# A change to a kernel

A Trainium2 kernel in Tile. Each change is traced through the code before it is run; then its result is given, and at the end why.

## The inputs

From the reference program:

~~~python
D_MODEL = 1024
BATCH = 1
SEQ = 512
DEPTH = 2
CHUNK = 64
POOL_WIDTH = D_MODEL // 2
POOL_WINDOWS = (2, 4, 8, 16)
N_POOL_GROUPS = len(POOL_WINDOWS)
POOL_GROUP = POOL_WIDTH // N_POOL_GROUPS
ATTN_WIDTH = D_MODEL - POOL_WIDTH
HEAD_DIM = 64
N_HEADS = ATTN_WIDTH // HEAD_DIM
ROPE_DIM = HEAD_DIM // 4
ROPE_THETA = 500000.0
IDX_HEADS = 8
IDX_DIM = 64
IDX_ROPE_DIM = IDX_DIM // 4
TOPK_MAX = 256
Q_BLOCK = 64
D_FF = 4 * D_MODEL
EPS = 1e-6
SPLITS = (POOL_WIDTH, ATTN_WIDTH, ATTN_WIDTH, ATTN_WIDTH, IDX_HEADS * IDX_DIM, IDX_DIM, IDX_HEADS)
IN_WIDTH = sum(SPLITS)
SPLIT_POINTS = tuple(int(v) for v in np.cumsum(SPLITS)[:-1])
kernel_name = "hymba_pool_dsa_sandwich_trunk"
_drawn_inputs = setup_inputs
def setup_inputs(seed: int = 0) -> dict:
    key = jax.random.key(seed)
    ks = jax.random.split(key, 12)
    f32 = jnp.float32
    def gain(k):
        return 1.0 + 0.02 * jax.random.normal(k, (DEPTH, D_MODEL), f32)
    x = jax.random.normal(ks[0], (BATCH, SEQ, D_MODEL), f32)
    positions = jnp.broadcast_to(jnp.arange(SEQ, dtype=jnp.int32)[None, :], (BATCH, SEQ)).astype(jnp.int32)
    return {
        "x": x,
        "positions": positions,
        "g_pre_mix": gain(ks[1]),
        "w_in": jax.random.normal(ks[2], (DEPTH, D_MODEL, IN_WIDTH), f32) * D_MODEL ** -0.5,
        "w_pool": jax.random.normal(ks[3], (DEPTH, N_POOL_GROUPS, POOL_GROUP, POOL_GROUP), f32) * POOL_GROUP ** -0.5,
        "pool_scale": 1.0 + 0.02 * jax.random.normal(ks[4], (DEPTH, POOL_WIDTH), f32),
        "w_out": jax.random.normal(ks[5], (DEPTH, D_MODEL, D_MODEL), f32) * D_MODEL ** -0.5,
        "g_post_mix": gain(ks[6]),
        "g_pre_ffn": gain(ks[7]),
        "w_ff1": jax.random.normal(ks[8], (DEPTH, D_MODEL, D_FF), f32) * D_MODEL ** -0.5,
        "w_ff2": jax.random.normal(ks[9], (DEPTH, D_FF, D_MODEL), f32) * D_FF ** -0.5,
        "g_post_ffn": gain(ks[10]),
    }
def setup_inputs(seed=0):
    import zlib
    import numpy as np
    out = dict(_drawn_inputs(seed))
    spreads = {}
    factors = {'pool_scale': 9.402,
     'g_pre_ffn': 2.922,
     'g_post_ffn': 9.391,
     'g_pre_mix': 2.849,
     'g_post_mix': 3.01}
    for name, (base, spread) in spreads.items():
        noise = np.random.default_rng([zlib.crc32(name.encode()), seed]).standard_normal(out[name].shape)
        drawn = base * np.exp(spread * noise) if base else spread * noise
        out[name] = __import__('jax').numpy.asarray(drawn.astype(out[name].dtype))
    for name, factor in factors.items():
        out[name] = (out[name] * factor).astype(out[name].dtype)
    return out
~~~

## The kernel

This version passes the check below. Parts that the changes do not touch are left out, as marked.

~~~python
import math
from contextlib import ExitStack
import numpy as np
import concourse.bass as bass
import concourse.tile as tile
from concourse import mybir
from concourse.masks import make_identity
from concourse._compat import with_exitstack
F32 = mybir.dt.float32
F32R = mybir.dt.float32r
I32 = mybir.dt.int32
AF = mybir.ActivationFunctionType
OP = mybir.AluOpType
P = 128
S = 512
NT = S // P
D = 1024
KC = D // P
# ... lines 19 to 23 left out
TOPK = 128
EPS = 1e-6
ROPE_THETA = 500000.0
WINDOWS = (2, 4, 8, 16)
IDX_W = 584
WMAX = 584
# ... lines 30 to 35 stand in the diff
def mod_2pi_pieces(value, bits, count):
    out, rest = [], value
    for _ in range(count):
        if rest == 0.0:
            out.append(0.0)
            continue
        e = math.floor(math.log2(abs(rest))) - bits + 1
        piece = round(rest / 2.0 ** e) * 2.0 ** e
        out.append(piece)
        rest -= piece
    return out
def two_pi_exact():
    from fractions import Fraction
    return 2 * Fraction(314159265358979323846264338327950288419716939937510, 10 ** 50)
def centred_pieces(power, bits, count):
    from fractions import Fraction
    tp = two_pi_exact()
    if power is None:
        rest = tp
    else:
        v = Fraction(2 ** power)
        rest = v - round(v / tp) * tp
    out = []
    for _ in range(count):
        f = abs(float(rest))
        e = math.floor(math.log2(f)) - bits + 1
        unit = Fraction(2) ** e
        piece = round(rest / unit) * unit
# ... lines 64 to 72 stand in the diff
        self.n_load = self.n_split = 0
        self.raw = {}
        self.split_engine = lambda i: "pool"
    def add(self, src, r0, nrows, c0, ncols):
        ids = []
        for r in range(r0, r0 + nrows, 2 * P):
            k = len(self.loads)
            n = min(2, (r0 + nrows - r) // P)
            self.loads.append((src, r, n, c0, ncols))
            for j in range(n):
                ids.append(len(self.chunks))
                self.chunks.append((k, j, ncols))
        return ids
    def start(self):
        for _ in range(NRAW):
            self._load()
        for _ in range(NWS):
            self._split()
    def _load(self):
        if self.n_load >= len(self.loads):
            return
        src, r, n, c0, ncols = self.loads[self.n_load]
# ... lines 95 to 108 stand in the diff
        raw = self.raw[k][:, j, :n]
# ... lines 110 to 117 stand in the diff
    def get(self, i):
        assert i < self.n_split, (i, self.n_split)
        return self.tiles[i]
    def done(self):
        self._split()
@with_exitstack
# ... lines 124 to 144 stand in the diff
        return t4p.tile([P, 1024], F32R, name=name, tag="t4")
# ... lines 146 to 161 stand in the diff
        p["idx"] = ws.add(w_in[l], 0, D, OFF_I, IDX_W)
        p["k"] = ws.add(w_in[l], 0, D, OFF_K, 512)
# ... lines 164 to 175 stand in the diff
                p["ff1", b] = ws.add(w_ff1[l], 0, D, 512 * b, 512)
            for hf in range(2):
                p["ff2", g, hf] = ws.add(w_ff2[l], 1024 * g, 1024, 512 * hf, 512)
        plan.append(p)
    gains = {}
# ... lines 181 to 187 stand in the diff
    identf = cst.tile([P, P], F32, name="identf")
    make_identity(nc, identf)
    ident = cst.tile([P, P], F32R, name="ident")
    dve.tensor_copy(ident, identf)
    neg_half = cst.tile([P, 1], F32, name="neg_half")
    pool.memset(neg_half, -0.5)
    recip = cst.tile([P, 16], F32, name="recip")
# ... lines 195 to 208 stand in the diff
        invt = cst.tile([P, 1, 8], F32, name="invt")
        for j in range(8):
            pool.memset(invt[:, 0, j:j + 1], float(inv[j]))
        shp = [P, NT, 8]
        buf = t4p.tile([P, 8, NT, 8], F32, name="ropebuf", tag="t4")
        ang, m1, m2, nn, tv, a2, a3, a4 = [buf[:, i] for i in range(8)]
        dve.tensor_tensor(ang, posf.to_broadcast(shp), invt.to_broadcast(shp), op=OP.mult)
        def nearest(dst, src, e):
            magic = 1.5 * 2.0 ** (23 + e)
            dve.tensor_scalar(dst, src, magic, None, op0=OP.add)
            dve.tensor_scalar(dst, dst, magic, None, op0=OP.subtract)
        def madd(acc, src, c):
            dve.scalar_tensor_tensor(acc, src, c, acc, op0=OP.mult, op1=OP.add)
        nearest(m1, ang, 21)
        dve.tensor_tensor(tv, ang, m1, op=OP.subtract)
        nearest(m2, tv, 11)
        dve.tensor_tensor(tv, tv, m2, op=OP.subtract)
        dve.tensor_scalar(m1, m1, 2.0 ** -21, None, op0=OP.mult)
        dve.tensor_scalar(m2, m2, 2.0 ** -11, None, op0=OP.mult)
# ... lines 228 to 232 left out
        dve.tensor_scalar(nn, tv, 1.0 / (2.0 * math.pi), None, op0=OP.mult)
# ... lines 234 to 241 left out
        dve.scalar_tensor_tensor(a3, a2, -1.0, a2, op0=OP.mult, op1=OP.max)
        dve.tensor_scalar(a4, a3, -1.0, math.pi / 2.0, op0=OP.mult, op1=OP.add)
        for hf in range(2):
            act.activation(sinT[:, :, 8 * hf:8 * hf + 8], a2, AF.Sin)
            act.activation(cosT[:, :, 8 * hf:8 * hf + 8], a4, AF.Sin)
    rope_tables()
    def rstd_of(parts):
        r = small(4, "rstd")
        if len(parts) == 2:
            dve.tensor_tensor(r[:, 0:1], parts[0], parts[1], op=OP.add)
# ... lines 252 to 254 left out
        dve.tensor_scalar(r[:, 1:2], s, 1.0 / D, EPS, op0=OP.mult, op1=OP.add)
        pool.tensor_tensor(r[:, 2:3], r[:, 1:2], neg_half, op=OP.pow)
        return r[:, 2:3]
    def pre_norm(t, gain):
        big = t8("h").bitcast(F32)
        h = big[:, 0:D]
        ss = small(1, "ss")
        act.activation(big[:, D:2 * D], xs[t], AF.Square, accum_out=ss)
        rs = rstd_of([ss])
        for hf in range(2):
            c = slice(512 * hf, 512 * hf + 512)
            dve.scalar_tensor_tensor(h[:, c], xs[t][:, c], rs, gain[:, c], op0=OP.mult, op1=OP.mult)
            ps = pm("hT")
            for j in range(4):
                pe.transpose(ps[:, j * P:(j + 1) * P], h[:, (4 * hf + j) * P:(4 * hf + j + 1) * P], identf)
            pv = ps.rearrange("p (a b) -> p a b", a=4)
            hi = A[:, 0, 4 * hf:4 * hf + 4, t * P:(t + 1) * P]
            act.activation(hi, pv, AF.Copy)
            dve.tensor_tensor(A[:, 1, 4 * hf:4 * hf + 4, t * P:(t + 1) * P], pv, hi.bitcast(F32),
                              op=OP.subtract)
    def post_norm(t, halves, gain):
        big = t8("pn").bitcast(F32)
        ss = small(2, "ss2")
        for hf in range(2):
            act.activation(big[:, 512 * hf:512 * hf + 512], halves[hf], AF.Square,
                           accum_out=ss[:, hf:hf + 1])
        rs = rstd_of([ss[:, 0:1], ss[:, 1:2]])
        for hf in range(2):
            c = slice(512 * hf, 512 * hf + 512)
            dve.scalar_tensor_tensor(big[:, c], halves[hf], rs, gain[:, c], op0=OP.mult, op1=OP.mult)
            dve.tensor_tensor(xs[t][:, c], xs[t][:, c], big[:, c], op=OP.add)
    PASSES = ((0, 0), (0, 1), (1, 0))
    def mm3(ps, lhs, rhs, first, last):
        for i, (a, b) in enumerate(PASSES):
            pe.matmul(ps, lhs(a), rhs(b), start=first and i == 0, stop=last and i == 2)
    def tok(t):
        return slice(t * P, (t + 1) * P)
    def rope(row, t, heads):
        v = row.rearrange("p (h d) -> p h d", d=HD)[:, :, 0:16]
        tmp = t2("rt")[:, :heads * 32].rearrange("p (a h d) -> p a h d", a=2, h=heads)
        shp = [P, heads, 16]
        dve.tensor_tensor(tmp[:, 0], v, cosT[:, t:t + 1, :].to_broadcast(shp), op=OP.mult)
        dve.tensor_tensor(tmp[:, 1], v, sinT[:, t:t + 1, :].to_broadcast(shp), op=OP.mult)
        dve.tensor_tensor(v[:, :, 0:8], tmp[:, 0, :, 0:8], tmp[:, 1, :, 8:16], op=OP.subtract)
        dve.tensor_tensor(v[:, :, 8:16], tmp[:, 0, :, 8:16], tmp[:, 1, :, 0:8], op=OP.add)
    def heads_stacked(dst_hl, row, heads):
        r = row.rearrange("p (h o d) -> p h o d", o=1, d=HD)
        act.activation(dst_hl[:, :, 0:1], r, AF.Copy)
        dve.tensor_tensor(dst_hl[:, :, 1:2], r, dst_hl[:, :, 0:1].bitcast(F32), op=OP.subtract)
    def heads_doubled(dst, row, heads):
        r = row.rearrange("p (h o d) -> p h o d", o=1, d=HD).to_broadcast([P, heads, 2, HD])
        act.activation(dst[:, 0], r, AF.Copy)
        dve.tensor_tensor(dst[:, 1], r, dst[:, 0].bitcast(F32), op=OP.subtract)
    def transposed(dst, srcs, eng):
        ps = pm("tr", F32R)
        n = len(srcs)
        for j, s_ in enumerate(srcs):
            pe.transpose(ps[:, j * P:(j + 1) * P], s_, ident)
        pv = ps[:, :n * P].rearrange("p (a b) -> p a b", a=n)
        if eng == "act":
            act.activation(dst, pv, AF.Copy)
        else:
            dve.tensor_copy(dst, pv)
    def fl(ap):
        return ap.rearrange("p a b -> p (a b)")
    for t in range(NT):
        pre_norm(t, gains["pre_mix", 0])
    for l in range(DEPTH):
# ... lines 323 to 332 stand in the diff
        work, iqS = {}, {}
        score = {}
        for t in range(NT):
            n = P * (t + 1)
            banks = [psg.tile([P, 512], F32, name="pi", tag="pg")[:, :292] for _ in range(2)]
            for kc in range(KC):
                w = ws.get(p["idx"][kc])
                for hf in range(2):
                    mm3(banks[hf], lambda a: A[:, a, kc, tok(t)],
                        lambda b: w[:, b, 292 * hf:292 * hf + 292], kc == 0, kc == KC - 1)
                if t == NT - 1:
                    ws.done()
            row = t2("irow")
            act.activation(row[:, 0:292], banks[0], AF.Copy)
            act.activation(row[:, 292:576], banks[1][:, 0:284], AF.Copy)
            iw = small(8, "iw")
            act.activation(iw, banks[1][:, 284:292], AF.Copy, scale=float(np.float32(8 ** -0.5)))
            rope(row[:, :576], t, 9)
            hl = t4("ihl")
            hs = hl[:, :].rearrange("p (h a d) -> p h a d", h=8, a=2)
            heads_stacked(hs, row[:, 0:512], 8)
            ikh = t4("ikh")[:, 0:256].rearrange("p (a h o d) -> p a h o d", a=2, h=1, o=2)
            heads_doubled(ikh, row[:, 512:576], 1)
            iq = t4("iqS").rearrange("p (h n) -> p h n", h=8)
            for g in range(2):
                transposed(iq[:, 4 * g:4 * g + 4], [hl[:, (4 * g + j) * P:(4 * g + j + 1) * P] for j in range(4)],
                           "act" if g else "dve")
            transposed(ikD[:, :, tok(t)], [ikh[:, a].rearrange("p h o d -> p (h o d)") for a in range(2)], "act")
# ... lines 361 to 367 stand in the diff
                act.activation(r, ps, AF.Relu, scale=0.125)
                if h == 0:
                    dve.tensor_scalar(acc, r, iw[:, 0:1], 0.0, op0=OP.mult, op1=OP.add)
                else:
                    dve.scalar_tensor_tensor(acc, r, iw[:, h:h + 1], acc, op0=OP.mult, op1=OP.add)
            pool.memset(acc[0:64, n - 64:n], NOT_ALLOWED)
        bias = {}
        def select(t):
            n = P * (t + 1)
            acc = score[t]
            b = wkp.tile([P, n], F32, name=f"bias{t}", tag=f"bias{t}")
            bias[t] = b
            if n > TOPK:
                m8 = small(8, "m8")
                for i in range(TOPK // 8):
                    src = acc if i == 0 else b
                    dve.max(m8, src)
                    dve.match_replace(b, m8, src, REPLACED)
                dve.tensor_scalar(b, b, 2.0 * NOT_ALLOWED, None, op0=OP.is_le)
            else:
                dve.tensor_scalar(b, acc, 0.9 * NOT_ALLOWED, None, op0=OP.is_gt)
            dve.scalar_tensor_tensor(b, acc, 0.0, b, op0=OP.mult, op1=OP.is_lt)
            dve.tensor_scalar(b, b, 1.0, MASKED, op0=OP.subtract, op1=OP.mult)
        def rows_block(ids, evac):
            banks = [pg() for _ in range(NT)]
            for kc in range(KC):
                w = ws.get(ids[kc])
                for t in range(NT):
                    mm3(banks[t], lambda a: A[:, a, kc, tok(t)], lambda b: w[:, b, :512],
                        kc == 0, kc == KC - 1)
                ws.done()
            for t in range(NT):
                evac(t, banks[t])
        def evac_k(t, ps):
            row = t2("krow")[:, :512]
            act.activation(row, ps, AF.Copy)
            rope(row, t, H)
            hl = t4("khl")
            heads_stacked(hl.rearrange("p (h a d) -> p h a d", h=8, a=2), row, 8)
            for g in range(2):
                transposed(kS[:, 4 * g:4 * g + 4, tok(t)],
                           [hl[:, (4 * g + j) * P:(4 * g + j + 1) * P] for j in range(4)],
                           "act" if g else "dve")
        def evac_q(t, ps):
# ... lines 412 to 419 stand in the diff
        def evac_v(t, ps):
# ... lines 421 to 474 stand in the diff
                    st = small(4, "st")
                    dve.tensor_tensor_reduce(s, ps, bias[t], 1.0, -3.0e38, OP.add, OP.max, st[:, 0:1])
                    dve.tensor_scalar(st[:, 1:2], st[:, 0:1], -0.125, None, op0=OP.mult)
                    act.activation(s, s, AF.Exp, scale=0.125, bias=st[:, 1:2], accum_out=st[:, 2:3])
                    dve.reciprocal(st[:, 3:4], st[:, 2:3])
                    dve.tensor_scalar(s, s, st[:, 3:4], None, op0=OP.mult)
                    pt = pm("pt")
                    for c in range(nk):
                        pe.transpose(pt[:, c * P:(c + 1) * P], s[:, c * P:(c + 1) * P], identf)
# ... lines 484 to 523 stand in the diff
        facc = None
        for g in range(4):
# ... lines 526 to 553 stand in the diff
                        w = ws.get(ids[kc])
                        for j in range(4):
                            mm3(banks[j], lambda a: w[:, a, j * P:(j + 1) * P], lambda b: A[:, b, kc, :],
                                kc == 0, kc == KC - 1)
                        ws.done()
                    for j in range(4):
                        evac_f(j, banks[j], slice(0, S))
            if facc is None:
                facc = c0p.tile([P, NT, D], F32, name="facc", tag="c0")
            for hf in range(2):
                ids = p["ff2", g, hf]
                cs = slice(512 * hf, 512 * hf + 512)
                banks = [pg() for _ in range(NT)]
                last = g == 3 and hf == 1
# ... lines 568 to 574 stand in the diff
                    ws.done()
                if last:
                    for t in range(NT):
                        for c in range(4, KC):
                            step(c, t)
                            if t == NT - 1:
                                ws.done()
                for t in range(NT):
                    if g == 0:
                        act.activation(facc[:, t, cs], banks[t], AF.Copy)
                    else:
                        dve.tensor_tensor(facc[:, t, cs], banks[t], facc[:, t, cs], op=OP.add)
        for t in range(NT):
            post_norm(t, [facc[:, t, 0:512], facc[:, t, 512:1024]], gains["post_ffn", l])
# ... lines 589 to 595 stand in the diff
    import concourse.bacc as bacc
    from concourse.bass_utils import run_bass_kernel_spmd
    nc = bacc.Bacc("TRN2", target_bir_lowering=False, num_devices=1, dynamic_dma_scratch_size=1024)
    arrays, args = {}, []
    for name in _INS:
        a = np.ascontiguousarray(inputs[name])
        arrays[f"in_{name}_dram"] = a
        args.append(nc.dram_tensor(f"in_{name}_dram", a.shape, mybir.dt.from_np(a.dtype),
                                   kind="ExternalInput").ap())
    args.append(nc.dram_tensor("out_0_dram", (1, S, D), F32, kind="ExternalOutput").ap())
    with tile.TileContext(nc) as tc:
        hymba_trunk(tc, *args)
    r = run_bass_kernel_spmd(nc, [arrays], core_ids=[0])
    return r.results[0]["out_0_dram"]
~~~

## The check

Each version is built for the chip and then run in the instruction-level simulator with its race detector on. The run must end, and the outputs must be finite and agree with the reference within bounds. A version can fail by a data race, a semaphore race, a deadlock, NaN or inf, wrong values, a read of memory that it has not written, or a refusal by the build. The simulator fills memory that was never written with NaN and refuses most reads of bytes that still belong to an earlier tile. Tile gives a tile its slot at its first write; tiles of one tag take their slots in the order in which the code first writes them, while other ready work may be reordered; a deadlock over slots is found when the kernel is built.

## Change 1, to the kernel above

~~~diff
--- before.py
+++ after.py
@@ -30,6 +30,7 @@
 OFF_POOL, OFF_Q, OFF_K, OFF_V, OFF_I = 0, 512, 1024, 1536, 2048
 NWS = 8
 NRAW = 2
+OUT_ORDER = (0, 1, 2, 3, 4, 5, 6, 7)
 REPLACED = -3.0e38
 NOT_ALLOWED = -1.0e38
 MASKED = 1.0e30
@@ -64,9 +65,189 @@
         out.append(float(piece))
         rest -= piece
     return out
+class Planner:
+    LATENCY = {("pe", "pe"): 0, ("pe", "act"): 197, ("pe", "dve"): 197,
+               ("act", "act"): 34, ("act", "dve"): 152, ("act", "pe"): 377, ("act", "pool"): 170,
+               ("dve", "dve"): 127, ("dve", "act"): 128, ("dve", "pe"): 362, ("dve", "pool"): 203,
+               ("pool", "pool"): 102, ("pool", "dve"): 74, ("pool", "act"): 100, ("pool", "pe"): 309}
+    DMA_LANDS = 1600
+    CELL = 64
+    def __init__(self, nc):
+        self.nc = nc
+        self.ops = []
+        self.writer, self.readers = {}, {}
+        self.rings, self.before, self.first = {}, {}, {}
+        self.touched = {}
+    def engine(self, name, real):
+        return _Recorder(self, name, real)
+    def new_tile(self, ring, bufs, ap):
+        tiles = self.rings.setdefault(ring, [])
+        name = ap.tensor.name
+        self.before[name] = (tiles[-bufs] if len(tiles) >= bufs else None, tiles[-1] if tiles else None)
+        self.touched[name] = []
+        tiles.append(name)
+    def cells(self, ap):
+        name = ap.tensor.name
+        if name not in self.touched:
+            return None, ()
+        dims = list(ap.ap)
+        step = dims[0][0]
+        start, off = divmod(ap.offset, step) if step else (0, ap.offset)
+        rows = dims[0][1]
+        halves = (0, 1) if rows > 64 else ((1,) if start >= 64 else (0,))
+        offs = [off]
+        for st, n in dims[1:-1]:
+            offs = [o + st * i for o in offs for i in (range(n) if st else (0,))]
+        st, n = dims[-1] if len(dims) > 1 else (1, 1)
+        width = 1 + abs(st) * (n - 1)
+        out = set()
+        for o in offs:
+            for c in range(o // self.CELL, (o + width - 1) // self.CELL + 1):
+                for h in halves:
+                    out.add((name, c, h))
+        return name, out
+    def record(self, engine, cost, fn, writes, reads):
+        i = len(self.ops)
+        deps, soft = set(), set()
+        names = set()
+        for ap in list(writes) + list(reads):
+            name, _ = self.cells(ap)
+            if name is None or name in names:
+                continue
+            names.add(name)
+            if not self.touched[name]:
+                old, prev = self.before[name]
+                if old is not None:
+                    deps.update(self.touched[old])
+                    self.touched[old] = None
+                if prev is not None and self.touched[prev]:
+                    soft.add(self.touched[prev][0])
+            else:
+                soft.add(self.touched[name][0])
+            self.touched[name].append(i)
+        for ap in reads:
+            for c in self.cells(ap)[1]:
+                if c in self.writer:
+                    deps.add(self.writer[c])
+                self.readers.setdefault(c, []).append(i)
+        for ap in writes:
+            for c in self.cells(ap)[1]:
+                if c in self.writer:
+                    deps.add(self.writer[c])
+                deps.update(self.readers.get(c, ()))
+                self.writer[c] = i
+                self.readers[c] = []
+        deps.discard(i)
+        self.ops.append((engine, cost, fn, deps, soft - deps))
+    def lag(self, a, b):
+        ea, eb = self.ops[a][0], self.ops[b][0]
+        if ea == "sp":
+            return self.DMA_LANDS
+        return self.LATENCY.get((ea, eb), 150)
+    def issue(self):
+        import heapq
+        ops = self.ops
+        n = len(ops)
+        succ = [[] for _ in range(n)]
+        missing = [0] * n
+        for i, (_, _, _, deps, soft) in enumerate(ops):
+            for d in deps:
+                succ[d].append((i, True))
+            for d in soft:
+                succ[d].append((i, False))
+            missing[i] = len(deps) + len(soft)
+        rank = [0.0] * n
+        for i in range(n - 1, -1, -1):
+            tail = 0.0
+            for j, hard in succ[i]:
+                tail = max(tail, rank[j] + (self.lag(i, j) if hard else -ops[i][1]))
+            rank[i] = ops[i][1] + tail
+        ready = [0.0] * n
+        free, waiting, able = {}, {}, {}
+        for e in {o[0] for o in ops}:
+            free[e], waiting[e], able[e] = 0.0, [], []
+        for i in range(n):
+            if not missing[i]:
+                heapq.heappush(waiting[ops[i][0]], (0.0, i))
+        left = n
+        while left:
+            best = None
+            for e in free:
+                if able[e]:
+                    t = free[e]
+                elif waiting[e]:
+                    t = max(free[e], waiting[e][0][0])
+                else:
+                    continue
+                if best is None or t < best[0]:
+                    best = (t, e)
+            t, e = best
+            while waiting[e] and waiting[e][0][0] <= t:
+                _, i = heapq.heappop(waiting[e])
+                heapq.heappush(able[e], (self.key(i, rank), i))
+            _, i = heapq.heappop(able[e])
+            end = t + ops[i][1]
+            free[e] = end
+            ops[i][2]()
+            left -= 1
+            for j, hard in succ[i]:
+                ready[j] = max(ready[j], end + self.lag(i, j) if hard else t)
+                missing[j] -= 1
+                if not missing[j]:
+                    heapq.heappush(waiting[ops[j][0]], (ready[j], j))
+        self.planned = max(free.values())
+    def key(self, i, rank):
+        return -rank[i]
+class _Ring:
+    def __init__(self, planner, pool, bufs):
+        self.planner, self.pool, self.bufs = planner, pool, bufs
+    def tile(self, shape, dtype, name, tag=None):
+        ap = self.pool.tile(shape, dtype, name=name, tag=tag or name)
+        self.planner.new_tile((id(self.pool), tag or name), self.bufs, ap)
+        return ap
+class _Recorder:
+    def __init__(self, planner, name, real):
+        self.planner, self.name, self.real = planner, name, real
+    def __getattr__(self, method):
+        def call(*args, **kw):
+            out = kw["out"] if "out" in kw else args[0]
+            writes = [out] + ([kw["accum_out"]] if kw.get("accum_out") is not None else [])
+            if method == "tensor_tensor_reduce":
+                writes.append(args[7])
+            reads = [a for k, a in list(enumerate(args))[1:] + list(kw.items())
+                     if isinstance(a, bass.AP) and k not in ("out", "accum_out") and all(a is not w for w in writes)]
+            self.planner.record(self.name, self.cost(method, args, kw, out, reads),
+                                lambda: getattr(self.real, method)(*args, **kw), writes, reads)
+        return call
+    def cost(self, method, args, kw, out, reads):
+        def free(ap):
+            return math.prod(c for _, c in list(ap.ap)[1:])
+        def psum(ap):
+            return ap.space == bass.MemoryType.PSUM
+        n = free(out)
+        scalars = sum(free(a) == 1 and n > 1 for a in reads)
+        if self.name == "pe":
+            if method == "transpose":
+                return 56 if args[1].dtype == F32R else 109
+            return max(n / 2.4 + 2.5, 107 if free(args[1]) > 64 else 56)
+        if self.name == "act":
+            accum = kw.get("accum_out") is not None
+            return (53 if any(psum(a) for a in reads[:1]) else 93) + n / 1.2 + 93 * (accum + scalars)
+        if self.name == "dve":
+            if method in ("max", "match_replace"):
+                return 70 + 1.04 * free(args[-1] if method == "max" else args[2])
+            fast = method in ("tensor_copy", "tensor_scalar") and not any(psum(a) for a in [out] + reads)
+            return 70 + (0.52 if fast else 1.04) * n + 60 * scalars
+        if self.name == "pool":
+            if method == "memset":
+                return 50
+            return (70 + 1.2 * n) if method == "tensor_scalar" else (464 if n == 1 else 50 + 2.3 * n)
+        nbytes = math.prod(c for _, c in out.ap) * 4
+        return max(450.0, nbytes / 360.0)
 class WeightStream:
-    def __init__(self, nc, raw_pool, ws_pool):
-        self.nc, self.raw_pool, self.ws_pool = nc, raw_pool, ws_pool
+    def __init__(self, engines, raw_pool, ws_pool):
+        self.act, self.dve, self.pool, self.sp = engines
+        self.raw_pool, self.ws_pool = raw_pool, ws_pool
         self.loads = []
         self.chunks = []
         self.tiles = []
@@ -95,14 +276,13 @@
         t = self.raw_pool.tile([P, 2, WMAX], F32, name="wraw")
         self.raw[self.n_load] = t
         self.n_load += 1
-        self.nc.sync.dma_start(
+        self.sp.dma_start(
             t[:, :n, :ncols],
             src[r:r + n * P, c0:c0 + ncols].rearrange("(c p) n -> p c n", p=P))
     def _split(self):
         i = self.n_split
         if i >= len(self.chunks):
             return
-        nc = self.nc
         k, j, n = self.chunks[i]
         while k >= self.n_load:
             self._load()
@@ -110,8 +290,8 @@
         w = self.ws_pool.tile([P, 2, WMAX], F32R, name="ws")
         self.tiles.append(w)
         self.n_split += 1
-        nc.scalar.activation(w[:, 0, :n], raw, AF.Copy)
-        eng = nc.vector if self.split_engine(i) == "dve" else nc.gpsimd
+        self.act.activation(w[:, 0, :n], raw, AF.Copy)
+        eng = self.dve if self.split_engine(i) == "dve" else self.pool
         eng.tensor_tensor(w[:, 1, :n], raw, w[:, 0, :n].bitcast(F32), op=OP.subtract)
         if j == self.loads[k][2] - 1:
             self._load()
@@ -124,21 +304,31 @@
 def hymba_trunk(ctx: ExitStack, tc: tile.TileContext, x, positions, g_pre_mix, w_in, w_pool,
                 pool_scale, w_out, g_post_mix, g_pre_ffn, w_ff1, w_ff2, g_post_ffn, out):
     nc = tc.nc
-    pe, act, dve, pool = nc.tensor, nc.scalar, nc.vector, nc.gpsimd
-    cst = ctx.enter_context(tc.tile_pool(name="cst", bufs=1))
-    c0p = ctx.enter_context(tc.tile_pool(name="c0p", bufs=1))
-    c1p = ctx.enter_context(tc.tile_pool(name="c1p", bufs=1))
-    c2p = ctx.enter_context(tc.tile_pool(name="c2p", bufs=1))
-    gp = ctx.enter_context(tc.tile_pool(name="gp", bufs=2))
-    rawp = ctx.enter_context(tc.tile_pool(name="rawp", bufs=NRAW))
-    wsp = ctx.enter_context(tc.tile_pool(name="wsp", bufs=NWS))
-    t8p = ctx.enter_context(tc.tile_pool(name="t8p", bufs=2))
-    t4p = ctx.enter_context(tc.tile_pool(name="t4p", bufs=4))
-    t2p = ctx.enter_context(tc.tile_pool(name="t2p", bufs=6))
-    wkp = ctx.enter_context(tc.tile_pool(name="wkp", bufs=1))
-    tiny = ctx.enter_context(tc.tile_pool(name="tiny", bufs=8))
-    psg = ctx.enter_context(tc.tile_pool(name="psg", bufs=4, space=bass.MemoryType.PSUM))
-    psm = ctx.enter_context(tc.tile_pool(name="psm", bufs=4, space=bass.MemoryType.PSUM))
+    planner = Planner(nc)
+    pe, act, dve, pool, sp = [planner.engine(n, e) for n, e in (
+        ("pe", nc.tensor), ("act", nc.scalar), ("dve", nc.vector), ("pool", nc.gpsimd), ("sp", nc.sync))]
+    ctx.enter_context(tc.manual_schedule())
+    ctx.enter_context(nc.allow_non_contiguous_dma("rows of four bytes: positions and scales"))
+    def ring(name, bufs, space=bass.MemoryType.SB):
+        return _Ring(planner, ctx.enter_context(tc.tile_pool(name=name, bufs=bufs, space=space)), bufs)
+    cst = ring("cst", 1)
+    c0p = ring("c0p", 1)
+    c1p = ring("c1p", 1)
+    c2a = ring("c2a", 1)
+    c2b = ring("c2b", 1)
+    gp = ring("gp", 2)
+    rawp = ring("rawp", NRAW)
+    wsp = ring("wsp", NWS)
+    t8p = ring("t8p", 2)
+    t4p = ring("t4p", 4)
+    mxp = ring("mxp", 1)
+    t2p = ring("t2p", 6)
+    wkp = ring("wkp", 1)
+    tiny = ring("tiny", 4)
+    psg = ring("psg", 4, space=bass.MemoryType.PSUM)
+    psm = ring("psm", 2, space=bass.MemoryType.PSUM)
+    pss = ring("pss", 1, space=bass.MemoryType.PSUM)
+    pso = ring("pso", 1, space=bass.MemoryType.PSUM)
     def t8(name):
         return t8p.tile([P, 2048], F32R, name=name, tag="t8")
     def t4(name):
@@ -146,16 +336,18 @@
     def t2(name):
         return t2p.tile([P, WMAX], F32, name=name, tag="t2")
     def small(n, name):
-        return tiny.tile([P, 8], F32, name=name, tag="tiny")[:, :n]
+        return tiny.tile([P, 8], F32, name=name, tag=name)[:, :n]
     def pg(name="pg"):
         return psg.tile([P, 512], F32, name=name, tag="pg")
     def pm(name="pm", dt=F32):
         return psm.tile([P, 512], dt, name=name, tag="pm")
+    def pq(i, name="pq"):
+        return (pso if i % 2 else pss).tile([P, 512], F32, name=name, tag="po" if i % 2 else "pq")
     xs = [cst.tile([P, D], F32, name=f"x{t}") for t in range(NT)]
     for t in range(NT):
-        nc.sync.dma_start(xs[t], x[0, t * P:(t + 1) * P, :])
+        sp.dma_start(xs[t], x[0, t * P:(t + 1) * P, :])
     A = cst.tile([P, 2, KC, S], F32R, name="A")
-    ws = WeightStream(nc, rawp, wsp)
+    ws = WeightStream((act, dve, pool, sp), rawp, wsp)
     plan = []
     for l in range(DEPTH):
         p = {}
@@ -164,12 +356,12 @@
         p["q"] = ws.add(w_in[l], 0, D, OFF_Q, 512)
         p["v"] = ws.add(w_in[l], 0, D, OFF_V, 512)
         p["pool"] = ws.add(w_in[l], 0, D, OFF_POOL, 512)
-        for pair in range(2):
+        for pair in (1, 0):
             ids = []
-            for r in range(0, D, 2 * P):
-                a = ws.add(w_out[l], r, 2 * P, 0, 512)
-                b = ws.add(w_out[l], r, 2 * P, 512, 512)
-                ids += [(a[0], b[0]), (a[1], b[1])]
+            for kc in OUT_ORDER[::2]:
+                a = ws.add(w_out[l], kc * P, 2 * P, 0, 512)
+                b = ws.add(w_out[l], kc * P, 2 * P, 512, 512)
+                ids += [(kc, a[0], b[0]), (kc + 1, a[1], b[1])]
             p["out", pair] = ids
         for g in range(4):
             for b in (2 * g, 2 * g + 1):
@@ -181,7 +373,7 @@
     def load_gain(key, src, l):
         gt = gp.tile([P, D], F32, name="gain", tag="gain")
         row = src[l:l + 1, :]
-        nc.sync.dma_start(gt, row.to_broadcast([P, D]))
+        sp.dma_start(gt, row.to_broadcast([P, D]))
         gains[key] = gt
     load_gain(("pre_mix", 0), g_pre_mix, 0)
     ws.start()
@@ -195,14 +387,12 @@
     for t in range(16):
         pool.memset(recip[:, t:t + 1], 1.0 / (t + 1))
     pscale = cst.tile([P, DEPTH, 4], F32, name="pscale")
-    with nc.allow_non_contiguous_dma("per-channel scales"):
-        nc.sync.dma_start(pscale, pool_scale.rearrange("l (g p) -> p l g", p=P))
+    sp.dma_start(pscale, pool_scale.rearrange("l (g p) -> p l g", p=P))
     cosT = cst.tile([P, NT, 16], F32, name="cosT")
     sinT = cst.tile([P, NT, 16], F32, name="sinT")
     def rope_tables():
         posi = cst.tile([P, NT], I32, name="posi")
-        with nc.allow_non_contiguous_dma("positions"):
-            nc.sync.dma_start(posi, positions.rearrange("o (t p) -> p (o t)", p=P))
+        sp.dma_start(posi, positions.rearrange("o (t p) -> p (o t)", p=P))
         posf = cst.tile([P, NT, 1], F32, name="posf")
         dve.tensor_copy(posf.rearrange("p t o -> p (t o)"), posi)
         inv = (np.float64(ROPE_THETA) ** (-np.arange(8) / 8.0)).astype(np.float32)
@@ -323,10 +513,10 @@
         p = plan[l]
         kS = c0p.tile([P, H, S], F32R, name="kS", tag="c0")
         ikD = c1p.tile([P, 2, S], F32R, name="ikD", tag="c1")
-        qrow = c2p.tile([P, NT, 512], F32, name="qrow", tag="c2")
+        qrow = c2a.tile([P, NT, 512], F32, name="qrow", tag="c2a")
         wp = cst.tile([P, 2, 4, P], F32R, name=f"wp{l}", tag="wp")
         wpr = t2("wpr")[:, :512]
-        nc.sync.dma_start(wpr.rearrange("p (g n) -> p g n", g=4), w_pool[l].rearrange("g p n -> p g n"))
+        sp.dma_start(wpr.rearrange("p (g n) -> p g n", g=4), w_pool[l].rearrange("g p n -> p g n"))
         act.activation(wp[:, 0], wpr.rearrange("p (g n) -> p g n", g=4), AF.Copy)
         pool.tensor_tensor(wp[:, 1], wpr.rearrange("p (g n) -> p g n", g=4), wp[:, 0].bitcast(F32),
                            op=OP.subtract)
@@ -361,7 +551,7 @@
             acc = wkp.tile([P, n], F32, name=f"sc{t}", tag=f"sc{t}")
             score[t] = acc
             for h in range(H):
-                ps = pm("lg")[:, :n]
+                ps = pq(h, "lg")[:, :n]
                 for a in range(2):
                     pe.matmul(ps, iq[:, h], ikD[:, a, :n], start=a == 0, stop=a == 1)
                 r = t2("relu")[:, :n]
@@ -412,8 +602,7 @@
             act.activation(qrow[:, t], ps, AF.Copy)
             rope(qrow[:, t], t, H)
         rows_block(p["k"], evac_k)
-        select(0)
-        select(1)
+        select(3)
         rows_block(p["q"], evac_q)
         select(2)
         vS = c1p.tile([P, 2, NT, 512], F32R, name="vS", tag="c1")
@@ -421,54 +610,29 @@
             act.activation(vS[:, 0, t], ps, AF.Copy)
             dve.tensor_tensor(vS[:, 1, t], ps, vS[:, 0, t].bitcast(F32), op=OP.subtract)
         rows_block(p["v"], evac_v)
-        select(3)
-        banks = [pg() for _ in range(4)]
-        for kc in range(KC):
-            w = ws.get(p["pool"][kc])
-            for g in range(4):
-                mm3(banks[g], lambda a: w[:, a, g * P:(g + 1) * P], lambda b: A[:, b, kc, :],
-                    kc == 0, kc == KC - 1)
-            ws.done()
-        for g in range(4):
-            win = WINDOWS[g]
-            u = t2("u")
-            pool.memset(u[:, 0:16], 0.0)
-            act.activation(u[:, 16:528], banks[g], AF.Copy)
-            cur, lag = u, 1
-            while lag < win:
-                lo = 16 - (win - 2 * lag)
-                nxt = t2("win")
-                pool.tensor_tensor(nxt[:, lo:528], cur[:, lo:528], cur[:, lo - lag:528 - lag], op=OP.add)
-                cur, lag = nxt, 2 * lag
-            d = t2("d")
-            dve.scalar_tensor_tensor(d[:, 0:512], cur[:, 16:528], 1.0 / win, u[:, 16:528],
-                                     op0=OP.mult, op1=OP.subtract)
-            e = small(8, "edge") if win <= 8 else t2("edge")
-            dve.tensor_tensor(e[:, :win - 1], cur[:, 16:16 + win - 1], recip[:, :win - 1], op=OP.mult)
-            dve.tensor_tensor(d[:, 0:win - 1], e[:, :win - 1], u[:, 16:16 + win - 1], op=OP.subtract)
-            dh = t4("dh").rearrange("p (a n) -> p a n", a=2)
-            act.activation(dh[:, 0], d[:, 0:512], AF.Copy)
-            pool.tensor_tensor(dh[:, 1], d[:, 0:512], dh[:, 0].bitcast(F32), op=OP.subtract)
-            ps = pm("mix")
-            mm3(ps, lambda a: wp[:, a, g, :], lambda b: dh[:, b, :], True, True)
-            sc = pscale[:, l, g:g + 1]
-            act.activation(A[:, 0, g, :], ps, AF.Copy, scale=sc)
-            dve.scalar_tensor_tensor(A[:, 1, g, :], ps, sc, A[:, 0, g, :].bitcast(F32),
-                                     op0=OP.mult, op1=OP.subtract)
+        select(1)
+        select(0)
+        early = c2b.tile([P, 2, 4, 2 * P], F32R, name="early", tag="c2b")
+        def mixed(a, c, t, rows=slice(0, P)):
+            if c >= 4 and t >= 2:
+                return early[rows, a, c - 4, tok(t - 2)]
+            return A[rows, a, c, tok(t)]
         def attention(t):
             nk = t + 1
             n = P * nk
-            qd = t8("qd").rearrange("p (a h n) -> p a h n", a=2, h=8)
-            heads_doubled(qd.rearrange("p a h (o d) -> p a h o d", o=2), qrow[:, t], 8)
-            qT = [t4("qT").rearrange("p (a h n) -> p a h n", a=2, h=4) for _ in range(2)]
+            qT = []
             for g in range(2):
+                qd = t4("qd").rearrange("p (a h n) -> p a h n", a=2, h=4)
+                heads_doubled(qd.rearrange("p a h (o d) -> p a h o d", o=2),
+                              qrow[:, t, 256 * g:256 * g + 256], 4)
+                qT.append(t4("qT").rearrange("p (a h n) -> p a h n", a=2, h=4))
                 for a in range(2):
-                    transposed(qT[g][:, a], [qd[:, a, 4 * g + j] for j in range(4)], "act" if a else "dve")
+                    transposed(qT[g][:, a], [qd[:, a, j] for j in range(4)], "act" if a else "dve")
             for hp in range(4):
                 pT = t8("pT").rearrange("p (a c b n) -> p a c b n", a=2, c=4, b=2)
                 for b in range(2):
                     h = 2 * hp + b
-                    ps = pm("s")[:, :n]
+                    ps = pq(0, "s")[:, :n]
                     for a in range(2):
                         pe.matmul(ps, qT[h // 4][:, a, h % 4], kS[:, h, :n], start=a == 0, stop=a == 1)
                     s = t2("s")[:, :n]
@@ -484,40 +648,80 @@
                     pv = pt[:, :n].rearrange("p (c n) -> p c n", c=nk)
                     act.activation(pT[:, 0, :nk, b], pv, AF.Copy)
                     dve.tensor_tensor(pT[:, 1, :nk, b], pv, pT[:, 0, :nk, b].bitcast(F32), op=OP.subtract)
-                po = pm("po")[:, :256]
+                po = pq(1, "po")[:, :256]
                 for c in range(nk):
                     mm3(po, lambda a: vS[:, a, c, hp * P:(hp + 1) * P], lambda b: fl(pT[:, b, c]),
                         c == 0, c == nk - 1)
                 for b in range(2):
                     rs = slice(64 * b, 64 * b + 64)
                     src = po[rs, b * P:(b + 1) * P]
-                    hi = A[rs, 0, 4 + hp, tok(t)]
+                    hi = mixed(0, 4 + hp, t, rs)
                     act.activation(hi, src, AF.Copy)
-                    dve.tensor_tensor(A[rs, 1, 4 + hp, tok(t)], src, hi.bitcast(F32), op=OP.subtract)
+                    dve.tensor_tensor(mixed(1, 4 + hp, t, rs), src, hi.bitcast(F32), op=OP.subtract)
+        mix_engine = dve
+        def pooling_mixer():
+            banks = [pg("pool") for _ in range(4)]
+            for kc in range(KC):
+                w = ws.get(p["pool"][kc])
+                for g in range(4):
+                    mm3(banks[g], lambda a: w[:, a, g * P:(g + 1) * P], lambda b: A[:, b, kc, :],
+                        kc == 0, kc == KC - 1)
+                ws.done()
+            for g in range(4):
+                win = WINDOWS[g]
+                bank = banks[g]
+                mx = mxp.tile([P, 3, 544], F32, name="mx", tag="mx")
+                u, spare = mx[:, 0], [mx[:, 1], mx[:, 2]]
+                pool.memset(u[:, 0:16], 0.0)
+                act.activation(u[:, 16:528], bank, AF.Copy)
+                cur, lag = u, 1
+                while lag < win:
+                    lo = 16 - (win - 2 * lag)
+                    nxt = spare.pop(0)
+                    if cur is not u:
+                        spare.append(cur)
+                    mix_engine.tensor_tensor(nxt[:, lo:528], cur[:, lo:528], cur[:, lo - lag:528 - lag], op=OP.add)
+                    cur, lag = nxt, 2 * lag
+                d = spare[0]
+                dve.scalar_tensor_tensor(d[:, 0:512], cur[:, 16:528], 1.0 / win, u[:, 16:528],
+                                         op0=OP.mult, op1=OP.subtract)
+                e = u[:, 528:544]
+                dve.tensor_tensor(e[:, :win - 1], cur[:, 16:16 + win - 1], recip[:, :win - 1], op=OP.mult)
+                dve.tensor_tensor(d[:, 0:win - 1], e[:, :win - 1], u[:, 16:16 + win - 1], op=OP.subtract)
+                dh = mxp.tile([P, 2, 512], F32R, name="dh", tag="dh")
+                act.activation(dh[:, 0], d[:, 0:512], AF.Copy)
+                pool.tensor_tensor(dh[:, 1], d[:, 0:512], dh[:, 0].bitcast(F32), op=OP.subtract)
+                ps = pg("mix")
+                mm3(ps, lambda a: wp[:, a, g, :], lambda b: dh[:, b], True, True)
+                sc = pscale[:, l, g:g + 1]
+                act.activation(A[:, 0, g, :], ps, AF.Copy, scale=sc)
+                dve.scalar_tensor_tensor(A[:, 1, g, :], ps, sc, A[:, 0, g, :].bitcast(F32),
+                                         op0=OP.mult, op1=OP.subtract)
         load_gain(("post_mix", l), g_post_mix, l)
         load_gain(("pre_ffn", l), g_pre_ffn, l)
         def out_pair(pair):
             ids = p["out", pair]
             tt = (2 * pair, 2 * pair + 1)
             banks = [[pg() for _ in range(2)] for _ in tt]
-            for kc in range(KC):
+            for n, (kc, *halves) in enumerate(ids):
                 for i, t in enumerate(tt):
                     for hf in range(2):
-                        w = ws.get(ids[kc][hf])
-                        mm3(banks[i][hf], lambda a: A[:, a, kc, tok(t)], lambda b: w[:, b, :512],
-                            kc == 0, kc == KC - 1)
-                if kc % 2 == 1:
+                        w = ws.get(halves[hf])
+                        mm3(banks[i][hf], lambda a: mixed(a, kc, t), lambda b: w[:, b, :512],
+                            n == 0, n == KC - 1)
+                if n % 2 == 1:
                     for _ in range(4):
                         ws.done()
             for i, t in enumerate(tt):
                 post_norm(t, banks[i], gains["post_mix", l])
                 pre_norm(t, gains["pre_ffn", l])
+        attention(3)
+        pooling_mixer()
+        attention(2)
+        attention(1)
         attention(0)
-        attention(1)
+        out_pair(1)
         out_pair(0)
-        attention(2)
-        attention(3)
-        out_pair(1)
         load_gain(("post_ffn", l), g_post_ffn, l)
         if l + 1 < DEPTH:
             load_gain(("pre_mix", l + 1), g_pre_mix, l + 1)
@@ -526,28 +730,31 @@
             f1 = []
             for bi in range(2):
                 blk = 2 * g + bi
-                f = (c1p if bi == 0 else c2p).tile([P, 2, 4, S], F32R, name="f1", tag="c1" if bi == 0 else "c2")
+                if bi == 0:
+                    f = [c2a.tile([P, 4, S], F32R, name="f1h", tag="c2a"), c2b.tile([P, 4, S], F32R, name="f1l", tag="c2b")]
+                else:
+                    f = c1p.tile([P, 2, 4, S], F32R, name="f1", tag="c1")
+                    f = [f[:, 0], f[:, 1]]
                 f1.append(f)
                 ids = p["ff1", blk]
                 def evac_f(j, ps, cols):
                     r = t2("fr")[:, :ps.shape[1]]
                     act.activation(r, ps, AF.Relu)
                     dve.tensor_tensor(r, r, r, op=OP.mult)
-                    act.activation(f[:, 0, j, cols], r, AF.Copy)
-                    pool.tensor_tensor(f[:, 1, j, cols], r, f[:, 0, j, cols].bitcast(F32), op=OP.subtract)
+                    act.activation(f[0][:, j, cols], r, AF.Copy)
+                    pool.tensor_tensor(f[1][:, j, cols], r, f[0][:, j, cols].bitcast(F32), op=OP.subtract)
                 if blk == 0:
-                    for tp in range(2):
+                    for tp in (1, 0):
                         cols = slice(256 * tp, 256 * tp + 256)
-                        banks = [pm("pf") for _ in range(4)]
-                        for kc in range(KC):
-                            w = ws.get(ids[kc])
-                            for j in range(4):
-                                mm3(banks[j][:, :256], lambda a: w[:, a, j * P:(j + 1) * P],
+                        for j in range(4):
+                            bank = pq(j, "pf")[:, :256]
+                            for kc in range(KC):
+                                w = ws.get(ids[kc])
+                                mm3(bank, lambda a: w[:, a, j * P:(j + 1) * P],
                                     lambda b: A[:, b, kc, cols], kc == 0, kc == KC - 1)
-                            if tp == 1:
-                                ws.done()
-                        for j in range(4):
-                            evac_f(j, banks[j][:, :256], cols)
+                                if tp == 0 and j == 3:
+                                    ws.done()
+                            evac_f(j, bank, cols)
                 else:
                     banks = [pg() for _ in range(4)]
                     for kc in range(KC):
@@ -568,7 +775,7 @@
                 def step(c, t):
                     w = ws.get(ids[c])
                     f = f1[c // 4]
-                    mm3(banks[t], lambda a: f[:, a, c % 4, tok(t)], lambda b: w[:, b, :512], c == 0, c == KC - 1)
+                    mm3(banks[t], lambda a: f[a][:, c % 4, tok(t)], lambda b: w[:, b, :512], c == 0, c == KC - 1)
                 for c in range(4 if last else KC):
                     for t in range(NT):
                         step(c, t)
@@ -589,7 +796,8 @@
             if l + 1 < DEPTH:
                 pre_norm(t, gains["pre_mix", l + 1])
             else:
-                nc.sync.dma_start(out[0, tok(t), :], xs[t])
+                sp.dma_start(out[0, tok(t), :], xs[t])
+    planner.issue()
 _INS = ["x", "positions", "g_pre_mix", "w_in", "w_pool", "pool_scale", "w_out", "g_post_mix",
         "g_pre_ffn", "w_ff1", "w_ff2", "g_post_ffn"]
 def kernel(**inputs):
~~~

### Trace

1. Hunks in order.
   - `OUT_ORDER` is the identity over 8 chunks.
   - `Planner`, `_Ring` and `_Recorder` are added. Engine calls are recorded, then emitted by `planner.issue()`.
   - `WeightStream` takes recorded engines.
   - Pools: `c2p` becomes `c2a`/`c2b`; `mxp` is new; `tiny` has 4 slots per name; PSUM is split into psg 4, psm 2, pss 1, pso 1.
   - `w_out` loads go pair 1 first; DMAs move to `sp`.
   - Logits, scores and `po` use `pq`; selects run 3, 2, 1, 0.
   - `early` holds attention output of tokens 2 and 3. `qd` is split into two t4 tiles.
   - The pooling mixer moves between attention(3) and attention(2), with scratch in `mx` and `dh`.
   - `out_pair(1)` precedes `out_pair(0)`. The first ff1 block runs one bank at a time. `f1` becomes pairs.

2. Can the planner emit an operation before its producer? `record` adds `self.writer[c]` for each read cell, and for writes the previous writer and all readers. Every edge runs from a lower to a higher index, so the graph has no cycle. `issue` emits an operation only when `missing[j]` is zero. Cells are 64 elements wide and split into two partition halves, so rounding only adds edges. For `hi` at rows 64 to 127, `divmod` gives start 64 and half 1; a 128-row reader takes both halves.

3. Are any operands missed? In `dve.max(m8, src)` the write is `m8` and the read is `src`. In `match_replace(b, m8, b, ...)` the repeated object `b` drops out of reads but stays in writes, so ordering holds. `tensor_tensor_reduce` has `st` at argument 7, matching `args[7]`. AP-valued `scale` and `bias` are read from `kw`; `accum_out` is a write. DRAM names are not in `touched` and return `(None, ())`. `make_identity(nc, identf)` bypasses the recorder, but it is emitted before `issue()`, ahead of every reader.

4. Can slots deadlock? A tile's first operation depends on all of `self.touched[old]`, where old is `bufs` tiles back, and softly on the previous tile's first operation. This needs old to be finished in recording order.
   - t4 in attention: qd, qT, qd, qT is four tiles; the next call's `qd` replaces the first `qd`, whose transposes are recorded.
   - psg in the mixer: four banks, then `mix` for g=0 replaces banks[0], already copied by `act.activation(u[:, 16:528], bank, AF.Copy)`. At g=3 `mix` replaces banks[3], likewise already copied.
   - gains, two slots: `post_ffn` replaces `post_mix` after both out_pair calls; `pre_mix` of the next layer replaces `pre_ffn`, equally finished.
   - c2a runs qrow, f1h, f1h and so on; c2b runs early, f1l; c1 runs ikD, vS, f1. Each predecessor's printed readers are recorded first.
   First writes follow ring order, and one global emission order feeds all queues, so no cycle of waits appears.

5. Weight stream. Out chunks per pair of kc are a0, a1, b0, b1; ids are `(kc, a[0], b[0]), (kc + 1, a[1], b[1])`. After n=1, four `done` calls replace exactly those four. Pair 1 is planned first and used first. No weight is fetched in attention, so moving `pooling_mixer` keeps pool chunks after v and before out. In ff1 block 0 all eight chunks stay through tp=1 and tp=0 and are released at `tp == 0 and j == 3`: eight releases.

6. Does attention(3) overwrite the normalized input that pooling still needs? `c >= 4 and t >= 2` sends its output to `early`, shape [P,2,4,256], columns `tok(1)` for t=3 and `tok(0)` for t=2. A is untouched until all 8 chunks of the pooling matmuls are recorded. The mixer then writes A chunks 0 to 3. attention(1) and (0) write chunks 4 to 7, columns 0 to 255. `out_pair(1)` reads chunks 0 to 3 from A and 4 to 7 from `early`; its `pre_norm` rewrites only columns 256 to 511. `out_pair(0)` reads columns 0 to 255, still mixed. Then ff1 with tp=1 reads columns 256 to 511. The same function places and fetches, so the layout agrees.

7. Mixer scratch. win=2: lo=16, nxt=m1, d=m2. win=4: lo=14 into m1, lo=16 into m2, m1 returned, d=m1. win=8: lo=10, 12, 16; each read starts where the prior step began; the end is in m1 with d=m2. win=16: lo=2, 4, 8, 16; the first read starts at u column 1, zeroed by the memset of 0:16. `nxt` is popped before `cur` is appended, so they never coincide. `e = u[:, 528:544]` is 16 wide for at most 15 values and is written before read. No unwritten byte is touched.

8. PSUM: 4+2+1+1 = 8 banks of 2 KiB, each tile one bank. Every accumulation group has its own bank, including `bank = pq(j, "pf")`. The Trainium skill's PSUM page says a `first_mm` clears bits over a whole bank per quadrant; no second accumulating group is open in one of these banks. GpSimd operands in the new lines are all SBUF: `mx`, `dh`, `f`, `r`, weights.

9. SBUF bytes per partition. cst: x 16384, A 32768, identities 1024, wp 4096, small ones 736, giving 55008. c0, c1, c2a, c2b: 49152. gains 8192. raw 9344. ws 37376. t8 16384. t4 16384. mxp 6528+4096 = 10624. t2 14016. wkp 10240. tiny six names × 4 × 32 = 768. The sum is 227488. The SBUF page of the Trainium skill gives 224 KiB = 229376 active, with 16 KiB usual scratch. The former kernel sums to about 216352, above 208 KiB, so the full 16 KiB is not taken; `dynamic_dma_scratch_size=1024` leaves about 228,200 if taken per partition. The margin is about 700 bytes: tight, but inside.

10. Remaining shapes. `heads_doubled` on 256 columns fills [P,4,2,64], half of `qd`. `f1` pairs are [P,4,512] in both branches, and `step` indexes `f[a][:, c % 4, tok(t)]`. selects finish before any attention; all four bias tiles exist. The names `MemoryType.SB` and `manual_schedule` and the uniqueness of tile names cannot be settled from the printed lines; no printed line contradicts them.

11. Weighing: no fault was found. The riskiest new access is attention(3) writing before the pooling matmuls, closed by `return early[rows, a, c - 4, tok(t - 2)]`. The chief residual risk is the build's space limit and builder interface. The version is expected to pass.

Verdict before the run: it passes the check (chance of passing: 77 in 100).

### Result

The version passed the check.

## Why change 1 passed

A near version deadlocked:

~~~text
DeadlockException: Deadlock detected!
Tile wraw_441 (needed by I-3460, InstDMACopy from kernel.py::219) is waiting for a slot of tag 'wraw' (without tag= or offset=, a tile's tag is its name) of pool 'rawp' (bufs=2); all of that tag's slots are held by wraw_368, wraw_371.
Tile tr_329 (needed by I-2988, InstMatmult from kernel.py::219) is waiting for a slot of tag 'pm' of pool 'psm' (bufs=2); all of that tag's slots are held by tr_324, tr_325.
If the tiles on a line above must be live at the same time, raise bufs= for their tag or give some of them another tag.
  line 812, in kernel: with tile.TileContext(nc) as tc:
~~~

From that version to this one:

~~~diff
--- before.py
+++ after.py
@@ -123,5 +123,6 @@
                 if prev is not None and self.touched[prev]:
                     soft.add(self.touched[prev][0])
-            assert self.touched[name] is not None, ("used after its slot went on", name)
+            else:
+                soft.add(self.touched[name][0])
             self.touched[name].append(i)
         for ap in reads:
@@ -660,13 +661,14 @@
         mix_engine = dve
         def pooling_mixer():
+            banks = [pg("pool") for _ in range(4)]
+            for kc in range(KC):
+                w = ws.get(p["pool"][kc])
+                for g in range(4):
+                    mm3(banks[g], lambda a: w[:, a, g * P:(g + 1) * P], lambda b: A[:, b, kc, :],
+                        kc == 0, kc == KC - 1)
+                ws.done()
             for g in range(4):
                 win = WINDOWS[g]
-                bank = pg("pool")
-                for kc in range(KC):
-                    w = ws.get(p["pool"][kc])
-                    mm3(bank, lambda a: w[:, a, g * P:(g + 1) * P], lambda b: A[:, b, kc, :],
-                        kc == 0, kc == KC - 1)
-                    if g == 3:
-                        ws.done()
+                bank = banks[g]
                 mx = mxp.tile([P, 3, 544], F32, name="mx", tag="mx")
                 u, spare = mx[:, 0], [mx[:, 1], mx[:, 2]]
~~~

The easiest place to break is a tile touched by several operations on different cells. `transposed` writes `ps` with up to four `pe.transpose` calls. Only the tile's first recorded operation takes `deps.update(self.touched[old])`, the wait on the tile whose slot it inherits; the other transposes share no cell with it. The passing code ties them to it with `else:` / `soft.add(self.touched[name][0])`. `issue` then cannot emit a later transpose until the first is emitted, so no tile asks for a slot before all accessors of the old tile are emitted.

The near version had only an `assert` there. A later transpose, which has no edge to the old tile, could become ready sooner, be emitted first and become the tile's real first write, ahead of the old tile's remaining accessors. The message fits: `tr_329`, needed by an `InstMatmult`, waits for tag `pm` while `tr_324` and `tr_325` hold both slots. The `wraw_441` wait is likely downstream, since each raw tile has one DMA writer; the message does not name the pair that closes the cycle. The pooling loop's bank order also differed, but the message names no `psg` tile. Restoring either hunk alone: not run.

The deciding rule, slot at first write, comes from the check as stated; the ordering edge comes from the code.

On a chip. No chip run of this version is shown, and a pass in the simulator leaves that open.

The trace in hindsight. The forecast was right. Only one phrase is off, step 10's "half of `qd`": `heads_doubled` writes `dst[:, 0]` and `dst[:, 1]`, each [P,4,2,64], so it fills all of `qd`, and the shapes still fit. Step 4 decided it, with "First writes follow ring order", which is true, but it spoke only of "A tile's first operation" and never cited the `else` branch that keeps the recorded first operation first. That is the line the near version lacked, so the reason is incomplete. Step 2's acyclic graph alone did not exclude a slot deadlock; the near version's recorded edges also run forward. Step 9's 227488 bytes recount correctly, given the left-out lines add no tile, and leave a margin of about 700 bytes. The pass settles step 10's doubts about `MemoryType.SB`, `manual_schedule` and tile names, and that the space fits.

To carry over. When a kernel gains its own instruction reordering over slot-allocated tiles, check that every operation on a tile, not only the first recorded one, is ordered after the operation that carries the wait for the old slot. A dependency graph built from overlapping bytes does not give that order to writes of separate parts of one tile.
